# A change to a kernel

A Trainium2 kernel in raw Bass. Each change is traced through the code before it is run; then its result is given, and at the end why.

## The inputs

From the reference program:

~~~python
D_MODEL = 1024
BATCH = 1
SEQ = 512
DEPTH = 1
CHUNK = 64
QBLOCK = 128
PEER_BLOCK = 128
D_MIX = D_MODEL
SSD_WIDTH = D_MIX // 2
SSD_HEAD_DIM = 64
SSD_HEADS = SSD_WIDTH // SSD_HEAD_DIM
SSD_GROUPS = 2
SSD_HPG = SSD_HEADS // SSD_GROUPS
SSD_STATE = 128
SSD_CONV = 4
SSD_CONV_CH = SSD_WIDTH + 2 * SSD_GROUPS * SSD_STATE
DIFF_WIDTH = D_MIX - SSD_WIDTH
DIFF_HEAD_DIM = 64
DIFF_HEADS = DIFF_WIDTH // (2 * DIFF_HEAD_DIM)
ROPE_THETA = 10000.0
IN_WIDTH = SSD_WIDTH + SSD_CONV_CH + SSD_HEADS + 3 * DIFF_WIDTH
PEER_HEADS = 8
PEER_NKEYS = 128
PEER_EXPERTS = PEER_NKEYS * PEER_NKEYS
PEER_TOPK = 16
PEER_QDIM = 256
PEER_HALF = PEER_QDIM // 2
PLE_DIM = 256
EPS = 1e-6
kernel_name = "hybrid_ssd_diffattn_peer_block"
~~~

The reference program's inputs, by name, type and shape:

~~~text
x: float32 [1, 512, 1024]
p: float32 [1, 1, 512, 256]
positions: int32 [1, 512]
norm_mix_g: float32 [1, 1024]
w_in: float32 [1, 1024, 3080]
conv_w: float32 [1, 4, 1024]
conv_b: float32 [1, 1024]
dt_bias: float32 [1, 8]
a_log: float32 [1, 8]
d_skip: float32 [1, 8]
ssd_norm_g: float32 [1, 512]
q_norm_g: float32 [1, 64]
k_norm_g: float32 [1, 64]
lam_vecs: float32 [1, 4, 64]
diff_norm_g: float32 [1, 128]
w_out: float32 [1, 1024, 1024]
norm_ffn_g: float32 [1, 1024]
peer_wq: float32 [1, 1024, 2048]
peer_k1: float32 [1, 128, 128]
peer_k2: float32 [1, 128, 128]
peer_u: float32 [1, 16384, 1024]
peer_v: float32 [1, 16384, 1024]
ple_proj: float32 [1, 256, 1024]
ple_norm_g: float32 [1, 1024]
ple_gate_norm_g: float32 [1, 1024]
ple_gate_w: float32 [1, 1024, 1024]
~~~

## The kernel

This version passes the check below. Parts that the changes do not touch are left out, as marked.

~~~python
import collections
import functools
import math
from contextlib import ExitStack
import numpy as np
import concourse.bass as bass
from concourse import mybir
F32 = mybir.dt.float32
F32R = mybir.dt.float32r
I32 = mybir.dt.int32
BF16 = mybir.dt.bfloat16
U32 = mybir.dt.uint32
# ... lines 13 to 15 left out
P = 128
T = 512
D = 1024
TB = T // P
DC = D // P
HD = 64
SSD_H, SSD_G, SSD_N, SSD_W = 8, 2, 128, 512
HPG = SSD_H // SSD_G
TAPS = 4
DIFF_H = 4
CHUNK = 64
XBC_C = 1024 // P
PH, NK, TOPK = 8, 128, 16
LISTS = 2 * PH
# ... lines 30 to 49 left out
K_END = 736
# ... lines 51 to 53 left out
C_END = 64
UR = 4
# ... lines 56 to 58 left out
KB = 1024
# ... lines 60 to 64 left out
DT = T - P
# ... lines 66 to 68 left out
XT = 16
XG = P // XT
XK = PAIRS // XG
DS = DT - XT
# ... lines 73 to 79 left out
        self.eng, self.sem, self.count, self.last = eng, sem, {}, None
# ... lines 81 to 84 left out
        self.last = (sem, n)
# ... lines 86 to 100 left out
class Weights:
    WIDTH = 256
    PIECE = 2
    def __init__(self, sb, new_sem, tag, count, raw=None, hi=None, lo=None, first_in_pieces=False):
        self.count, self.pieces = count, DC // self.PIECE if first_in_pieces else 1
        ring = lambda name, dtype: [t[:, i, :, :] for t in [sb(f"{tag}_w_{name}", [P, 2, DC, self.WIDTH], dtype)] for i in range(2)]
        self.raw = raw or ring("raw", F32)
        self.hi = hi or ring("hi", F32R)
        self.lo = lo or ring("lo", F32R)
        self.loaded, self.hi_ready, self.lo_ready = (
            [new_sem(f"{tag}_w_{n}{i}") for i in range(2)] for n in ("loaded", "hi_ready", "lo_ready"))
# ... lines 112 to 123 left out
    def cut_first(self, pool):
        for k in range(self.pieces):
            cs = slice(k * self.PIECE, (k + 1) * self.PIECE)
            pool.wait_ge(self.piece_loaded[k], 16)
            pool.tensor_scalar(self.hi[0][:, cs, :], self.raw[0][:, cs, :], 1.0, 1.0, ALU.mult, ALU.mult).then_inc(self.hi_ready[0], 1)
            pool.wait_ge(self.hi_ready[0], k + 1)
            pool.tensor_tensor(self.lo[0][:, cs, :], self.raw[0][:, cs, :], self.hi[0][:, cs, :].bitcast(F32), ALU.subtract)\
                .then_inc(self.lo_ready[0], 1)
    def load(self, sp, n, src):
        if n >= 2:
            sp.wait_ge(self.lo_ready[n % 2], self.cuts(n - 2))
        sp.dma_start(self.raw[n % 2], src.rearrange("p (c n) -> p c n", c=DC)).then_inc(self.loaded[n % 2], 16)
    def cut_one(self, pool, n):
# ... lines 137 to 140 left out
        pool.tensor_scalar(self.hi[s], self.raw[s], 1.0, 1.0, ALU.mult, ALU.mult).then_inc(self.hi_ready[s], 1)
        pool.wait_ge(self.hi_ready[s], self.cuts(n))
        pool.tensor_tensor(self.lo[s], self.raw[s], self.hi[s].bitcast(F32), ALU.subtract).then_inc(self.lo_ready[s], 1)
# ... lines 144 to 148 left out
    def ready(self, pe, n):
        pe.wait_ge(self.lo_ready[n % 2], self.cuts(n))
        return self.hi[n % 2], self.lo[n % 2]
# ... lines 152 to 162 left out
        last = pe.matmul(out, left(1, d), right(0, d), start=False, stop=closes and final, skip_group_check=shared_bank)
    return last
def turn_blocks(pe, bank, name, made, per_block, src, ident):
    outs = {}
    def turn(t, c):
        if c not in outs:
            outs[c] = bank.take(pe, name, c)
# ... lines 170 to 182 left out
def mixer_tiles():
    out = []
    def add(name, ready, value, ring):
        out.append((name, ready, value, ring))
# ... lines 187 to 230 left out
            add(("csb", t, g), "decay_ready", 2 * t + g + 1, AHEAD_BANKS)
    scan_ahead(0)
    add(("cb", 0), "m_ready", 2, CB_BANK)
    scan_ahead(1)
    for t in range(TB):
        if t + 1 < TB:
            add(("cb", t + 1), "m_ready", 2 * t + 4, CB_BANK)
        add(("y", t), "y_added", t + 1, Y_BANK)
        if t:
            add(("yo", t), "y_ready", t, YO_BANK)
        if t < TB - 1:
            add(("st", t), "state_ready", t + 1, STATE_BANK)
        if t == 0:
            for k in range(Z_EARLY, TB):
                add(("z", TB + k), "z_copied", TB + k - Z_EARLY + 1, AHEAD_BANKS)
        if t + 2 < TB:
            scan_ahead(t + 2)
    for c in range(DC // 2):
        add(("yTs", c), "nT_ready", DC + DC // 2 + c + 1, (4, 5, 6, 7))
    for t in range(TB):
        add(("h", t), "h_ready", t + 1, (t,))
    for t in range(TB):
        add(("h", TB + t), "h_ready", TB + t + 1, FROM_FOUR)
    for c in range(DC):
        add(("hnT", c), "hn_ready", c + 1, FROM_FOUR)
    for f in range(LISTS):
# ... lines 257 to 263 stand in the diff
        self.index, self.place, self.before = {}, {}, {}
        turn, last = collections.Counter(), {}
        for n, (name, ready, value, ring) in enumerate(tiles):
            b = ring[turn[ring] % len(ring)]
            turn[ring] += 1
            self.index[name], self.place[name], self.before[name] = n, b, last.get(b)
            last[b] = (ready, value)
    def end(self, *name):
        return self.done, self.index[name] + 1 - self.skip
    def at(self, *name):
        return self.psum[:, self.place[name], :]
    def take(self, pe, *name):
        if self.before[name]:
            s, v = self.before[name]
            pe.wait_ge(self.sems[s], v)
        return self.at(*name)
    def filled(self, eng, *name):
        eng.wait_ge(self.done, self.index[name] + 1 - self.skip)
        return self.at(*name)
def mixer_and_retrieval(nc, shared, io, h_dram, e_dram, hx_dram):
    h = shared["h"]
    con, cols = shared["con"], shared["cols"]
    hn_hi, hn_lo, scores, hn_at = (shared[k] for k in ("hn_hi", "hn_lo", "scores", "hn_at"))
    hn = (hn_hi, hn_lo)
    N_XBC = 6
    N_PLE = N_XBC + XBC_C // 2
    N_Z = N_PLE + 1
    N_OUT = N_Z + 2
    N_Q = N_OUT + 4
    new_sem = Semaphores(nc)
    with ExitStack() as ctx:
        sb = lambda n, s, d=F32: ctx.enter_context(nc.sbuf_tensor(n, s, d))
        names = ["high_ready", "nT_ready", "x_again", "wdt_hi_ready", "wdt_lo_ready", "conv_done", "dtT_ready", "dtraw_done", "v_ready", "z_copied", "z_ready", "qkT_ready", "xs_ready",
                 "btok_ready", "ncs_ready", "decay_ready", "m_ready", "y_ready", "state_ready", "probs_ready",
                 "attnT_ready", "o_ready", "h_ready", "const_loaded", "dtw_loaded", "pe_tile", "act_line",
                 "dve_line", "sumsq_ready", "root_ready", "xn_ready", "sine_asked", "sine_ready",
                 "qksq_ready", "qksum_ready", "qkroot_ready", "qk_ready", "xbc_ready", "abs_ready", "edt_ready",
                 "dt_asked", "lam_asked", "lam_exp", "xdt_ready", "ecs_ready", "attn_ready", "bias_ready",
                 "fin_sq", "fin_root", "mix_ready", "aexp_ready", "alog_go",
                 "hsq_ready", "hsum_ready", "hroot_ready", "hxn_ready", "hhigh_ready", "hn_ready", "qT_ready", "scores_ready",
                 "k_loaded", "gain_loaded", "h_stored", "row_ready", "late_stored", "con_loaded", "cols_loaded", "p_loaded", "pThi_ready", "pT_ready", "e_ready", "e_stored",
# ... lines 305 to 318 stand in the diff
                              + [(sem["attn_summed"], TB), bank.end("h", TB - 1)]
                              + [(sem["attn_summed"], 2 * TB), bank.end("h", 2 * TB - 1)]
                              + [bank.end("pq", 2 * n + 1) for n in range(LISTS // 2)])
        wdt_at = nc.sbuf_base
        wdt = sb("m_wdt", [P, DC, SSD_H])
        ident16 = nc.alloc_sbuf_tensor_at("m_ident16", [P, P], BF16, offset=wdt_at)
        neg16 = nc.alloc_sbuf_tensor_at("m_neg16", [P, P], BF16, offset=nc.sbuf_base)
        wdt_hi = sb("m_wdt_hi", [P, DC, SSD_H], F32R)
        wdt_lo = sb("m_wdt_lo", [P, DC, SSD_H], F32R)
        rows = sb("m_rows", [P, R_END])
        qx_at = nc.sbuf_base
        nT_hi = sb("m_nT_hi", [P, DC, T], F32R)
        nT_lo = sb("m_nT_lo", [P, DC, T], F32R)
        nT = (nT_hi, nT_lo)
        qx = nc.alloc_sbuf_tensor_at("r_qx", [P, LISTS, T], F32, offset=qx_at)
        mix = h
        at = lambda n, s, kb, d=F32: nc.alloc_sbuf_tensor_at(n, s, d, offset=hn_at + kb * KB)
        zs = at("m_zs", [P, TB, SSD_W], 0)
        v = at("m_v", [P, TB, 512], 8)
        xs = at("m_xs", [P, TB, SSD_W], 16)
        btok = at("m_btok", [P, TB, SSD_G * SSD_N], 24)
        tab = at("m_tab", [P, 4, TB, 2, HD // 2], 28)
        xbcT = at("m_xbcT", [P, XBC_C, T], 32)
        qkT = at("m_qkT", [P, 2 * DIFF_H, T], 48)
        e = at("e_raw", [P, TB, D], 16)
        pin = at("e_p", [P, TB, PLE], 0)
        yd = [at(f"m_yd_{part}", [P, DC // 2, T], 48 + 8 * i, F32R) for i, part in enumerate(("hi", "lo"))]
# ... lines 346 to 354 left out
        pT_hi = nc.alloc_sbuf_tensor_at("e_pT_hi", [P, PC, T], F32R, offset=pT_at)
# ... lines 356 to 361 left out
        pT_lo = nc.alloc_sbuf_tensor_at("e_pT_lo", [P, PC, T], F32R, offset=dec_at)
# ... lines 363 to 387 left out
        qT = lambda hh: qkT[:, hh, :]
        kT = lambda hh: qkT[:, DIFF_H + hh, :]
        units = [(b, hh) for b in range(TB) for hh in range(DIFF_H)]
        block = ctx.enter_context(nc.Block())
        @block.sync
        def _(sp):
# ... lines 394 to 430 left out
            for n in range(2, LISTS // 2):
                weights.load(sp, N_Q + n, io["w_q"][n])
            for n in range(N_Q + LISTS // 2 - 2, N_Q + LISTS // 2):
                sp.wait_ge(weights.lo_ready[n % 2], weights.cuts(n))
                for s in (2 * (n % 2), 2 * (n % 2) + 1):
                    sp.dma_start(u_raw[:, s, :], io["u_t"][s]).then_inc(tile_loaded[s], 16)
            sp.wait_ge(sem["h_stored"], 16 * TB)
            sp.wait_ge(sem["row_ready"], 2)
            sp.dma_start(hx_dram, xn(TB - 1)[P - XT:P, :]).then_inc(sem["late_stored"], 16)
            sp.wait_ge(sem["late_stored"], 16)
        @block.gpsimd
        def _(pool):
# ... lines 443 to 448 left out
            for n in range(2, N_Q + LISTS // 2):
# ... lines 450 to 452 left out
            for s in range(U_FIRST):
                pool.wait_ge(hi_ready[s], 1)
                pool.tensor_tensor(u_lo[:, s, :], u_raw[:, s, :], u_hi[:, s, :].bitcast(F32), ALU.subtract).then_inc(lo_ready[s], 1)
        @block.tensor
        def _(pe):
# ... lines 458 to 461 left out
            def project(n, name, half, t, made=None, cut_in=None, part=None):
                w = (weights.hi[0], weights.lo[0]) if cut_in else weights.ready(pe, n)
                out = (bank.at if part else functools.partial(bank.take, pe))(name, half * TB + t)[:, 0:256]
# ... lines 465 to 469 left out
            for n in range(N_XBC):
                if n == 4:
                    pe.wait_ge(sem["wdt_lo_ready"], 1)
                    out = bank.take(pe, "dtT", 0)
                    wd = (wdt_hi, wdt_lo)
                    tile_done(product(pe, out[0:SSD_H, :], lambda part, d: wd[part][:, d, :], lambda part, d: nT[part][:, d, :]))
                for t in range(TB):
                    project(n, "qkv"[n // 2], n % 2, t, made=(sem["nT_ready"], 0) if n == t == 0 else None,
                            cut_in=weights.lo_ready[0] if n == t == 0 else None)
                    if n == 4 and t == 1:
                        pe.wait_ge(sem["dtT_ready"], 1)
                        out = bank.take(pe, "dt", 0)
# ... lines 482 to 485 left out
            for i in range(2 * DIFF_H):
                out = bank.take(pe, "qkT", i)
                which, hh = i // DIFF_H, i % DIFF_H
                for b in range(TB):
                    last = pe.transpose(out[:, b * P:(b + 1) * P], qn[:, b, which, hh * P:(hh + 1) * P], ident)
                tile_done(last)
            pe.wait_ge(sem["p_loaded"], 16)
            for c in range(PC):
                out = bank.take(pe, "pT", c)
# ... lines 495 to 497 left out
            def score_unit(i):
                b, hh = units[i]
                kend = (b + 1) * P
                pair = [bank.take(pe, "s", i, c) for c in range(2)]
                for c in range(2):
                    rowsl = slice(c * HD, (c + 1) * HD)
                    tile_done(pe.matmul(pair[c][:, 0:kend], qT(hh)[rowsl, b * P:kend], kT(hh)[rowsl, 0:kend], start=True, stop=True))
            def layer_input(j):
# ... lines 506 to 508 left out
                out = bank.take(pe, "e", j)
# ... lines 510 to 515 left out
            def scan_input(c, part):
                w = weights.ready(pe, N_XBC + c // 2)
                out = bank.at("xbc", c) if part else bank.take(pe, "xbc", c)
# ... lines 519 to 533 left out
            for i in range(len(units) + 2):
# ... lines 535 to 538 left out
                if 0 <= i - 1 < len(units):
                    b, hh = units[i - 1]
                    pe.wait_ge(sem["attn_ready"], i)
                    out = bank.take(pe, "aT", i - 1)
# ... lines 543 to 545 left out
                if 0 <= i - 2:
                    b, hh = units[i - 2]
                    pe.wait_ge(sem["attnT_ready"], i - 1)
                    out = bank.take(pe, "o", i - 2)
                    for kb in range(b + 1):
                        last = pe.matmul(out[:, 0:P], attnT[:, i % 2, kb, :], v[:, kb, hh * P:(hh + 1) * P], start=(kb == 0), stop=(kb == b))
# ... lines 552 to 555 left out
            def turn_outputs(name, c0, made, per_block):
                outs = [bank.take(pe, name, c) for c in range(DC // 2)]
# ... lines 558 to 563 left out
            def attn_sums(half, t):
                w = wide(weights.ready(pe, N_OUT + 2 * half))
                out = bank.take(pe, "h", half * TB + t)
# ... lines 567 to 579 left out
            def scan_ahead(t):
                tok = slice(t * P, (t + 1) * P)
                out = bank.take(pe, "xsT", t)
# ... lines 583 to 585 left out
                out = bank.take(pe, "bc", t)
# ... lines 587 to 589 left out
                for g in range(SSD_G):
                    out = bank.take(pe, "csb", t, g)
# ... lines 592 to 597 left out
            def state_products(t):
                tok = slice(t * P, (t + 1) * P)
                out = bank.take(pe, "cb", t)
# ... lines 601 to 603 left out
            def scan_block(t):
# ... lines 605 to 607 left out
                out = bank.take(pe, "y", t)
                for hh in range(SSD_H):
                    last = pe.matmul(out[:, hh * HD:(hh + 1) * HD], Mt[t % 2][:, hh, :], xdt[t % 2][:, hh * HD:(hh + 1) * HD], start=True, stop=True)
                tile_done(last)
                if t:
                    pe.wait_ge(sem["state_ready"], t)
                    out = bank.take(pe, "yo", t)
# ... lines 615 to 617 left out
                if t < TB - 1:
                    pe.wait_ge(sem["btok_ready"], t + 1)
                    pe.wait_ge(sem["xdt_ready"], 2 * t + 2)
                    out = bank.take(pe, "st", t)
# ... lines 622 to 634 left out
                        project(N_Z + 1, "z", 1, k)
                if t + 2 < TB:
                    scan_ahead(t + 2)
                if t == TB - 2:
                    attn_sums(0, 1)
            attn_sums(0, 2)
            turn_outputs("yTs", 0, sem["scan_ready"], SSD_G)
            attn_sums(0, 3)
            for t in range(TB):
                scan_sums(0, t)
            for t in range(TB):
                attn_sums(1, t)
            for t in range(TB):
                scan_sums(1, t)
            turn_blocks(pe, bank, "hnT", sem["hxn_ready"], 1, lambda t, c: xn(t)[:, c * P:(c + 1) * P], ident)
            for f in range(LISTS):
                w = weights.ready(pe, N_Q + f // 2)
                out = bank.take(pe, "pq", f)
                tile_done(product(pe, out, lambda part, d: w[part][:, d, (f % 2) * P:(f % 2 + 1) * P], lambda part, d: hn[part][:, d, :],
                                  made=(sem["hn_ready"], 0) if f == 0 else None))
            pe.wait_ge(sem["k_loaded"], 16)
            pe.wait_ge(sem["qT_ready"], LISTS)
            for i in range(TB * LISTS // 4):
                t, f0 = i // 4, (i % 4) * 4
                out = bank.take(pe, "ps", i)
# ... lines 660 to 665 stand in the diff
            act.wait_ge(sem["eps_set"], 2)
            me.did(act.activation(small[:, 58:59], eps, ACT.Sqrt))
            for t in range(TB):
                act.wait_ge(x_loaded[t], 16)
                me.did(act.activation(mix[:, t, :], x_in[:, t, :], ACT.Square, accum_out=col(ss, t)), sem["sumsq_ready"])
                me.settle()
                me.did(act.activation(col(root, t), col(ss, t), ACT.Sqrt, scale=1.0 / D, bias=eps), sem["root_ready"])
            act.wait_ge(sem["cols_loaded"], 16)
            for c in range(DC):
                src = bank.filled(act, "xT", c)
                me.did(act.activation(nT_hi[:, c, :], src, ACT.Copy, scale=col(cols, C_MIX + c)), sem["high_ready"])
            act.wait_ge(sem["sine_asked"], 1)
            me.did(act.activation(ang[:, 3, :, :], ang[:, 0, :, :], ACT.Sin, scale=0.5), sem["sine_ready"])
            me.did(act.activation(ang[:, 4, :, :], ang[:, 0, :, :], ACT.Sin), sem["sine_ready"])
            for i in range(4 * TB):
                src = bank.filled(act, "qk"[i // (2 * TB)], i % (2 * TB))[:, 0:256]
                if i:
                    act.wait_ge(sem["qksum_ready"], i)
                me.did(act.activation(sqj[:, 0:256], src, ACT.Square), sem["qksq_ready"])
                act.wait_ge(sem["qksum_ready"], i + 1)
                me.did(act.activation(qks[:, 1, i, :], qks[:, 2, i, :], ACT.Sqrt, scale=1.0 / HD, bias=eps), sem["qkroot_ready"])
            me.did(act.copy(dtT, bank.filled(act, "dtT", 0)[0:SSD_H, :]), sem["dtT_ready"])
            act.wait_ge(sem["const_loaded"], 32)
            me.did(act.activation(a_rate, rows[:, R_ALOG:R_ALOG + 8], ACT.Exp), sem["aexp_ready"])
            act.wait_ge(sem["lam_asked"], 1)
# ... lines 691 to 712 left out
            for i in range(len(units) + 2):
                if i < len(units):
                    b, hh = units[i]
# ... lines 716 to 728 left out
                if 0 <= i - 1 < len(units):
                    b, hh = units[i - 1]
# ... lines 731 to 735 left out
                if 0 <= i - 2:
                    b, hh = units[i - 2]
                    src = bank.filled(act, "o", i - 2)
                    me.did(act.activation(qn[:, b, 0, hh * P:(hh + 1) * P], src[:, 0:P], ACT.Copy, scale=red[:, (i - 2) % 8, 6:7]), sem["o_ready"])
# ... lines 740 to 758 left out
            def decays(t):
# ... lines 760 to 768 left out
                for g in range(SSD_G):
# ... lines 770 to 773 left out
                    for r in range(HPG):
                        hh = g * HPG + r
                        me.did(act.activation(decs[t % 2][:, g, r, :], src[:, r * P:(r + 1) * P], ACT.Exp, bias=dts[:, X_NCS, t, hh:hh + 1]))
# ... lines 777 to 813 left out
            for c in range(DC):
                src = bank.filled(act, "hnT", c)
                me.did(act.activation(hn_hi[:, c, :], src, ACT.Copy, scale=col(cols, C_FFN + c)), sem["hhigh_ready"])
            weights.unused(act, N_Q - 1)
            for f in range(LISTS):
                src = bank.filled(act, "pq", f)
                me.did(act.copy(qx[:, f, :], src), sem["qT_ready"])
            for s in range(U_FIRST):
                act.wait_ge(tile_loaded[s], 16)
                act.copy(u_hi[:, s, :], u_raw[:, s, :]).then_inc(hi_ready[s], 1)
        @block.vector
        def _(dve):
# ... lines 826 to 887 left out
            DT = lambda i: dts[:, i, :, :]
# ... lines 889 to 914 left out
            def convolve(c):
# ... lines 916 to 918 left out
                for k in (2, 1, 0):
                    s = 3 - k
                    step(dve.scalar_tensor_tensor(xbcT[:, c, s:T], src[:, 0:T - s], tap(k), xbcT[:, c, s:T], ALU.mult, ALU.add),
                         sem["conv_done"] if k == 0 else None)
            def find_maxima(i):
                b, hh = units[i]
# ... lines 925 to 931 left out
            def combine(i):
                b, hh = units[i]
# ... lines 934 to 951 left out
            for t in range(TB):
                for hh in range(DIFF_H):
                    me.did(dve.scalar_tensor_tensor(mix[:, t, SSD_W + hh * P:SSD_W + (hh + 1) * P], qn[:, t, 0, hh * P:(hh + 1) * P],
                                                    col(rstdq, 8 + DIFF_H * t + hh), rows[:, R_DG:R_DG + P], ALU.mult, ALU.mult),
                           sem["mix_ready"] if hh == DIFF_H - 1 else None)
# ... lines 957 to 1017 left out
            me.did(dve.reciprocal(shared["e_rstd"][:, 0:TB], rootq[:, 24:28]))
# ... lines 1019 to 1029 left out
                        me.did(dve.tensor_scalar(xn(t), h[:, t, :], hst[:, 3, t:t + 1], None, ALU.mult), sem["hxn_ready"])
            dve.wait_ge(sem["e_stored"], 16 * TB)
            for c in range(DC):
                dve.wait_ge(sem["hhigh_ready"], c + 1)
                me.did(dve.scalar_tensor_tensor(hn_lo[:, c, :], bank.at("hnT", c), col(cols, C_FFN + c), hn_hi[:, c, :].bitcast(F32),
                                                ALU.mult, ALU.subtract), sem["hn_ready"])
            dve.wait_ge(sem["gain_loaded"], 16)
            dve.wait_ge(sem["h_stored"], 16 * TB)
            me.did(dve.tensor_tensor(h[:, TB - 1, :], xn(0), gain, ALU.mult), sem["row_ready"])
            dve.wait_ge(sem["pe_tile"], bank.index[("hnT", DC - 1)] + 1)
            me.did(dve.tensor_tensor(xn(TB - 1), xn(TB - 1), gain, ALU.mult), sem["row_ready"])
            for i in range(TB * LISTS // 4):
                src = bank.filled(dve, "ps", i)
                me.did(dve.tensor_copy(scores[:, i // 4, (i % 4) * 4:(i % 4) * 4 + 4, :], src.rearrange("p (l k) -> p l k", k=NK)),
                       sem["scores_ready"])
    new_sem.free()
def experts_and_embedding(nc, new_sem, shared, io, act_dram, gate_dram, h_dram, e_dram, hx_dram, xi_dram, xa_dram, out):
    con, hn_hi, hn_lo, scores, h = (shared[k] for k in ("con", "hn_hi", "hn_lo", "scores", "h"))
    hn_row = h[:, TB - 1, :]
    OPS = 5 * LISTS + 3 + 2 * len(BLOCKS) + 5 * PH + 2 + 6 + 4
    n_steps = NK
    turns = n_steps // UR
    n_body = DT // (8 * STEP_TOK)
    LOOP_C = LOOP_A + 8 * n_body
    OUTS = 2 * (TB - 1)
    with ExitStack() as ctx:
# ... lines 1056 to 1063 stand in the diff
        rows_known, dots_ready, w0_gelu = S("rows_known"), S("dots_ready"), S("w0_gelu")
        dve_line, hn_copied = S("dve_line"), S("hn_copied")
        ones_set, hx_loaded, x_known, x_stored, x_loaded = (S(n) for n in ("ones_set", "hx_loaded", "x_known", "x_stored", "x_loaded"))
        x_gelu, xa_stored, xa_back, x_weighted = (S(n) for n in ("x_gelu", "xa_stored", "xa_back", "x_weighted"))
        exp_ready, found_ready, all_turned, ids_ready = (S(n) for n in ("exp_ready", "found_ready", "all_turned", "ids_ready"))
# ... lines 1069 to 1075 stand in the diff
        turned = [psum[:, bank, 0:DT] for bank in (2, 6, 3)]
        iota_ps = psum[:, 6, DT:512]
        outs = [psum[:, o, :] for o in (2, 3, 6, 7, 0, 1)]
        raw_at = nc.sbuf_base
        lo_at = raw_at + 2 * UR * D * 4
        sb("s_tiles", [P, 3 * UR * D])
        raw, hi, lo = (shared[k] for k in ("raw", "hi", "lo"))
        assert raw_at == shared["ring_at"]
        more_at = nc.sbuf_base
        more_row = sb("s_more_row", [P, 1, D])
        acts = sb("s_acts", [P, UR, DT])
        w_at = nc.sbuf_base
        w_hi = sb("s_whi", [P, 2, UR, DT], F32R)
        w_lo = sb("s_wlo", [P, 2, UR, DT], F32R)
        late_rows = nc.alloc_sbuf_tensor_at("s_late_rows", [P, U_RING - TB, D], F32, offset=w_at + UR * DT * 4)
        hn_x = nc.alloc_sbuf_tensor_at("s_hn_x", [P, D], F32, offset=w_at)
        x_ids = nc.alloc_sbuf_tensor_at("s_x_ids", [P, PAIRS], U32, offset=w_at + D * 4)
        rows = [h[:, s, :] for s in range(TB - 1)] + [more_row[:, 0, :]] + [late_rows[:, s, :] for s in range(U_RING - TB)]
        gtile_at = nc.sbuf_base
        gtile = sb("s_gtile", [P, 2, NK, GT])
        work = gtile[:, :, :, :].rearrange("p a i t -> p a (i t)")
        match = [work[:, 0, 0:PH * FIRST * n].rearrange("p (h k c) -> p h k c", h=PH, k=FIRST) for n in (CAND_FIRST, CAND)]
        after_match = work[:, 0, PH * FIRST * CAND:]
        top = after_match[:, 0:PAIRS].rearrange("p (h k) -> p h k", h=PH)
        idi = after_match[:, 2 * PAIRS:4 * PAIRS].rearrange("p (j n) -> p j n", j=2).bitcast(I32)
        expert = psum[:, 2, 3 * PAIRS:4 * PAIRS].bitcast(I32)
        cut = {}
        at = 0
        for name, n in (("s_cur", LISTS * NK), ("best", LISTS * TOPK), ("bestf", LISTS * TOPK)):
            cut[name] = work[:, 1, at:at + n]
            at += n
        for name, bank, at_col, n in (("left", 2, 0, PAIRS), ("leftf", 2, PAIRS, PAIRS), ("cand0", 3, 0, PH * CAND),
                                      ("cand1", 6, 0, PH * CAND), ("cid", 7, 0, PH * CAND), ("posf", 2, 2 * PAIRS, PAIRS)):
            cut[name] = psum[:, bank, at_col:at_col + n]
        assert at <= NK * GT and PH * FIRST * CAND + 4 * PAIRS <= NK * GT
        assert PAIRS * 4 <= 512 and PH * CAND <= 512 and P <= 512 - DT
        s_cur = cut["s_cur"].rearrange("p (l k) -> p l k", l=LISTS)
        best, bestf = (cut[n].rearrange("p (l k) -> p l k", l=LISTS) for n in ("best", "bestf"))
# ... lines 1114 to 1116 left out
        vrows = nc.alloc_sbuf_tensor_at("s_vrows", [P, UR, D], F32, offset=shared["hn_at"])
# ... lines 1118 to 1131 left out
        x_acts = sb("s_x_acts", [P, XT])
# ... lines 1133 to 1136 left out
        besti = sb("s_besti", [P, LISTS, TOPK], U32)
# ... lines 1138 to 1140 left out
        hn_at, scores_at = shared["hn_at"], shared["hn_at"] + 32 * KB
        at = lambda name, shape, offset, dtype=F32: nc.alloc_sbuf_tensor_at(name, shape, dtype, offset=offset)
        W = [P, DC, Weights.WIDTH]
        e = at("e_e", [P, TB, D], hn_at)
        g_weights = Weights(
            sb, new_sem, "e", 4,
            raw=[at(f"e_w_raw{i}", W, hn_at + (16 + 8 * i) * KB)[:, :, :] for i in range(2)],
            hi=[at("e_w_hi0", W, gtile_at + 16 * KB, F32R)[:, :, :], at("e_w_hi1", W, scores_at, F32R)[:, :, :]],
            lo=[at("e_w_lo0", W, gtile_at + 24 * KB, F32R)[:, :, :], at("e_w_lo1", W, scores_at + 8 * KB, F32R)[:, :, :]])
        gain = at("e_gain", [P, D], more_at)
        junk = at("e_junk", [P, D], scores_at + 16 * KB)
        nT_hi = at("e_nT_hi", [P, DC, T], raw_at, F32R)
        nT_lo = at("e_nT_lo", [P, DC, T], lo_at, F32R)
# ... lines 1154 to 1157 left out
        cols, e_rstd = shared["cols"], shared["e_rstd"]
# ... lines 1159 to 1166 left out
        bank = Banks(psum, tiles, sem, sem["pe_tile"], skip=8)
# ... lines 1168 to 1170 left out
        block = ctx.enter_context(nc.Block())
        @block.sync
        def _(sp):
            def store_acts(step, s, turn):
                sp.wait_ge(act_ready[s], turn)
                sp.dma_start(act_dram[step], acts[:, s, :]).then_inc(act_stored[s], 16)
            def load_value(g, s):
                sp.wait_ge(lo_ready[s], g + turns)
                sp.dma_start(raw[:, s, :], io["v_t"][g * UR + s]).then_inc(tile_loaded[s], 16)
# ... lines 1180 to 1186 left out
            def load_scores(it, s):
                sp.wait_ge(lo_ready[s], it)
                sp.dma_start(raw[:, s, :], io["u_t"][it * UR + s]).then_inc(tile_loaded[s], 16)
                store_acts(it * UR + (s - UR), s, it)
            for g in range(XG):
                sp.dma_start(hn_x[g * XT:(g + 1) * XT, :], hx_dram).then_inc(hx_loaded, 16)
            sp.wait_ge(ones_set, 1)
            with sp.Fori(1, turns - 1) as it:
                for s in range(UR):
                    load_scores(it, s)
# ... lines 1197 to 1200 left out
            for s in range(UR):
                sp.wait_ge(act_stored[s], 16)
# ... lines 1203 to 1205 left out
            for s in range(UR):
                load_value(0, s)
                if s == 1:
                    for k in range(UR):
                        sp.wait_ge(act_stored[k], 16 * 2)
                    load_weights(1, 1, 0)
                store_acts(n_steps - UR + s, s, turns)
            for s in range(UR):
                sp.wait_ge(act_stored[s], 16 * turns)
# ... lines 1215 to 1245 left out
        def _(pool):
            pair_no = 0
            def low_part(n):
                s, it = n % UR, n // UR
                pool.wait_ge(hi_ready[s], it + 1)
                reached(pool, tile_used[s], it)
                pool.tensor_tensor(lo[:, s, :], raw[:, s, :], hi[:, s, :].bitcast(F32), ALU.subtract).then_inc(lo_ready[s], 1)
# ... lines 1253 to 1271 left out
                if n >= U_FIRST:
                    low_part(n)
                while pair_no < due(n):
                    gather()
            assert pair_no == PAIRS + XK
            def gather_values(n):
                k, g = n % UR, n // UR
                reached(pool, vrow_added[k], g)
                pool.indirect_dma_start(vrows[:, k, :], None, v_rows, bass.IndirectOffsetOnAxis(ap=v_row[:, n:n + 1], axis=0),
                                        bounds_check=NK * NK - 1).then_inc(vrow_loaded[k], 16)
            for n in range(UR - 1):
                low_part(n_steps + n)
            pool.wait_ge(tile_used[UR - 1], turns)
            for n in range(UR):
                gather_values(n)
            for n in range(UR, n_steps):
                if n % UR < UR - 1:
                    low_part(n_steps + n)
                gather_values(n)
            for par in range(2):
                pool.wait_ge(wg_ready[par], turns)
            g_weights.cut_one(pool, 0)
            for par in range(2):
                pool.wait_ge(wlo_ready[par], turns // 2)
            for n in range(1, 4):
                g_weights.cut_one(pool, n)
# ... lines 1298 to 1315 stand in the diff
                    score(it, s)
            for n in range(TURN_AT, TURN_AT + 2):
                score(n // UR, n % UR)
            pe.wait_ge(found_ready, 1)
            for j in range(3):
                for t in range(1, TB):
                    last = pe.transpose(turned[j][:, (t - 1) * P:t * P], found[:, t, j, :], ident)
            last.then_inc(all_turned, 1)
            for n in range(TURN_AT + 2, LOOP_A):
                score(n // UR, n % UR)
            def spread_and_score(j):
                for k in range(8):
                    par = k % 2
                    pe.wait_ge(spread_ready[par], 4 * j + k // 2 + 1)
                    for half in range(2):
                        reached(pe, gates_copied[half], 8 * j + k)
                        for n in range(4):
                            last = pe.matmul(psG[:, half, n, :], onehot[:, par, 0, 4 * half + n, :], onehot[:, par, 1, 4 * half + n, :],
                                             start=True, stop=True)
                        last.then_inc(gates_summed[half], 1)
                    score(2 * j + (LOOP_A // UR + k // UR), k % UR)
            spread_and_score(0)
            with pe.Fori(1, n_body) as j:
                spread_and_score(j)
            with pe.Fori(LOOP_C // UR, turns) as it:
                for s in range(UR):
                    score(it, s)
            def sum_values(g, par, turn, first=False, final=False):
                def add(o, s, ww, vv, start=False, stop=False):
                    t, half = o // 2, o % 2
                    return pe.matmul(outs[o], ww[:, par, s, t * P:(t + 1) * P], vv[:, s, half * 512:(half + 1) * 512], start=start, stop=stop)
                if first:
                    pe.wait_ge(whi_ready[par], turn)
                    pe.wait_ge(hi_ready[0], g + (turns + 1))
                    for o in range(OUTS):
                        add(o, 0, w_hi, hi, start=True)
                    pe.wait_ge(lo_ready[0], g + (turns + 1))
                    for o in range(OUTS):
                        add(o, 0, w_hi, lo)
                    pe.wait_ge(wlo_ready[par], turn)
                    for o in range(OUTS):
                        last = add(o, 0, w_lo, hi)
                    last.then_inc(tile_used[0], 1)
                else:
                    pe.wait_ge(wlo_ready[par], turn)
                for s in range(first, UR):
                    pe.wait_ge(lo_ready[s], g + (turns + 1))
                    for o in range(OUTS):
                        add(o, s, w_hi, hi)
                        add(o, s, w_hi, lo)
                        last = add(o, s, w_lo, hi, stop=(final and s == UR - 1))
                        if final and s == UR - 1:
                            last.then_inc(sem["out_done"], 1)
                    if not (final and s == UR - 1):
                        last.then_inc(tile_used[s], 1)
            for half in range(2):
                pe.wait_ge(gates_copied[half], 8 * n_body)
            for s in range(UR - 2, UR):
                pe.wait_ge(act_ready[s], turns)
# ... lines 1375 to 1382 left out
            for n in range(4):
# ... lines 1384 to 1386 left out
                for t in range(TB):
                    sums = bank.at("g", half * TB + t) if later else bank.take(pe, "g", half * TB + t)
# ... lines 1389 to 1393 left out
        def _(act):
            def split(it, s):
                act.wait_ge(tile_loaded[s], 16 * it + 16)
                reached(act, tile_used[s], it)
                reached(act, lo_ready[s], it)
                act.copy(hi[:, s, :], raw[:, s, :]).then_inc(hi_ready[s], 1)
            def gelu(it, s):
                act.wait_ge(tile_used[s], it + 1)
                reached(act, act_stored[s], 16 * it)
                act.activation(acts[:, s, 0:DS], psU[:, s % 2, 0:DS], ACT.Gelu).then_inc(act_ready[s], 1)
# ... lines 1404 to 1406 left out
            with act.Fori(1, EXP_AT // UR) as it:
                for s in range(UR):
                    split(it + (s + 2) // UR, (s + 2) % UR)
                    gelu(it, s)
            for n in range(EXP_AT, LOOP_A):
                if n == EXP_AT + 3:
# ... lines 1413 to 1415 left out
                    act.dma_start(xi_dram.rearrange("(g t) k -> t g k", g=XG), x_ids[P - XT:P, :].rearrange("t (g k) -> t g k", g=XG)).then_inc(x_stored, 16)
# ... lines 1417 to 1446 left out
            def take_back(g):
                act.dma_start(x_acts[g * XK:(g + 1) * XK, :], xa_dram[g * XT:(g + 1) * XT, :].rearrange("t k -> k t"), allow_slow_non_contiguous=True).then_inc(xa_back, 16)
# ... lines 1449 to 1452 left out
            with act.Fori(LOOP_C // UR, turns - 1) as it:
                for s in range(UR):
                    split(it + (s + 2) // UR, (s + 2) % UR)
                    gelu(it, s)
            def high_weights(par, turn, used):
                reached(act, tile_used[UR - 1], used)
# ... lines 1459 to 1499 left out
        def _(dve):
# ... lines 1501 to 1504 left out
            dve.memset(acts[:, :, DS:DT], 1.0).then_inc(ones_set, 1)
# ... lines 1506 to 1514 left out
            def retrieve(t, first_dot, n_dots):
# ... lines 1516 to 1522 left out
                for l in range(LISTS):
                    did(dve.max(best[:, l, 0:8], scores[:, t, l, :]))
                wait()
                for l in range(LISTS):
                    did(dve.max_index(besti[:, l, 0:8], best[:, l, 0:8], scores[:, t, l, :]))
                wait()
                for l in range(LISTS):
                    did(dve.match_replace(s_cur[:, l, :], best[:, l, 0:8], scores[:, t, l, :], LOWEST))
                wait()
                for l in range(LISTS):
                    did(dve.max(best[:, l, 8:16], s_cur[:, l, :]))
                wait()
                for l in range(LISTS):
# ... lines 1536 to 1552 left out
                for hh in range(PH):
                    did(dve.max(top[:, hh, 0:8], cand[0][:, hh, :]))
                wait()
                for hh in range(PH):
                    did(dve.max_index(pos[:, hh, 0:8], top[:, hh, 0:8], cand[0][:, hh, :]))
                for hh in range(PH):
                    did(dve.match_replace(cand[1][:, hh, :], top[:, hh, 0:8], cand[0][:, hh, :], LOWEST))
                wait()
                for hh in range(PH):
                    did(dve.max(top[:, hh, 8:16], cand[1][:, hh, :]))
                wait()
                for hh in range(PH):
                    did(dve.max_index(pos[:, hh, 8:16], top[:, hh, 8:16], cand[1][:, hh, :]))
# ... lines 1566 to 1621 left out
            for step_no in range(8 * n_body):
                if step_no == DS // STEP_TOK:
                    dve.wait_ge(xa_back, 16 * XG)
                    dve.tensor_tensor(pair[:, 1, DS:DT], pair[:, 1, DS:DT], x_acts[:, :], ALU.mult).then_inc(x_weighted, 1)
# ... lines 1626 to 1671 left out
            def low_values(g):
                dve.wait_ge(hi_ready[UR - 1], g + (turns + 1))
                dve.wait_ge(tile_used[UR - 1], g + turns)
                dve.tensor_tensor(lo[:, UR - 1, :], raw[:, UR - 1, :], hi[:, UR - 1, :].bitcast(F32), ALU.subtract).then_inc(lo_ready[UR - 1], 1)
# ... lines 1676 to 1718 left out
            dve.wait_ge(sem["root_ready"], 1)
            step(dve.reciprocal(st[:, 3, :, 0:1], st[:, 2, :, 0:1]), sem["rstd_ready"])
            dve.wait_ge(sem["e_loaded"], 16)
            dve.wait_ge(sem["gain_loaded"], 16)
            for i, (half, t, c0, c1) in enumerate(parts):
                cs = slice(half * 512 + c0, half * 512 + c1)
                g = gate[:, half * TB + t, c0:c1]
                step(dve.scalar_tensor_tensor(e[:, t, cs], e[:, t, cs], col(e_rstd, t), gain[:, cs], ALU.mult, ALU.mult))
                dve.wait_ge(sem["gate_ready"], i + 1)
                step(dve.tensor_tensor(g, g, e[:, t, cs], ALU.mult))
                me.did(dve.tensor_tensor(h[:, t, cs], h[:, t, cs], g, ALU.add), sem["added"])
    new_sem.free()
def block_kernel(nc, io, out):
    act_dram = nc.dram_tensor("act_scratch", [NK, P, DT], F32, kind="Internal").ap()
    gate_dram = nc.dram_tensor("gate_scratch", [DT // GT - KEPT, P, NK, GT], F32, kind="Internal").ap()
    h_dram = nc.dram_tensor("h_scratch", [TB, P, D], F32, kind="Internal").ap()
    e_dram = nc.dram_tensor("e_scratch", [TB, P, D], F32, kind="Internal").ap()
    hx_dram = nc.dram_tensor("late_rows_scratch", [XT, D], F32, kind="Internal").ap()
    xi_dram = nc.dram_tensor("late_ids_scratch", [P, XK], U32, kind="Internal").ap()
    xa_dram = nc.dram_tensor("late_acts_scratch", [P, XK], F32, kind="Internal").ap()
    with ExitStack() as ctx:
        sb = lambda c, n, s, d=F32: c.enter_context(nc.sbuf_tensor(n, s, d))
        shared = {"h": sb(ctx, "h", [P, TB, D]), "con": sb(ctx, "con", [P, K_END]), "cols": sb(ctx, "cols", [P, C_END]),
                  "e_rstd": sb(ctx, "e_rstd", [P, 2 * TB])}
        shared["hn_at"] = nc.sbuf_base
# ... lines 1744 to 1751 stand in the diff
def constants():
    con = np.zeros((P, K_END), np.float32)
    i = np.arange(P)
    con[:, K_ID:K_ID + P] = i[:, None] == i[None, :]
    con[:, K_TRI:K_TRI + P] = i[:, None] <= i[None, :]
    con[:, K_NEG:K_NEG + P] = np.where(i[:, None] > i[None, :], NEG, 0.0)
    con[:, K_IOTA:K_IOTA + P] = i[None, :]
    con[:, K_URO:K_URO + P] = i[None, :] < CHUNK
    con[:, K_NRO:K_NRO + CHUNK] = NEG
    con[:, K_INV:K_INV + HD // 2] = 1.0 / (10000.0 ** (np.arange(0, HD, 2) / HD)).astype(np.float32)
    return con
def by_feature(g):
    g = np.asarray(g)
    n = g.shape[0] // P
    return np.ascontiguousarray(g.reshape(n, P, -1).transpose(1, 0, 2).reshape(P, -1))
def half_tiles(w, order):
    rows = D // 2
    return np.ascontiguousarray(np.stack([by_feature(w[d * rows:(d + 1) * rows, c * 512:(c + 1) * 512]) for c in range(2) for d in order]))
def weight_tiles(w, width=Weights.WIDTH):
    return np.ascontiguousarray(np.stack([by_feature(w[:, a:a + width]) for a in range(0, w.shape[1], width)]))
def kernel(**inputs):
    from concourse import bacc
    from concourse.bass_utils import run_bass_kernel_spmd
    a = {k: np.asarray(v) for k, v in inputs.items()}
    one = {k: v[0] for k, v in a.items() if k not in ("x", "positions")}
# ... lines 1777 to 1781 left out
    arrays = {
        "x": a["x"][0], "positions": a["positions"].reshape(TB, P).T, "p": one["p"][0],
        "consts": constants(),
        "rows": np.ascontiguousarray(np.broadcast_to(line, (P, R_END))),
        "cols": np.concatenate([by_feature(one["norm_mix_g"][:, None]), by_feature(one["norm_ffn_g"][:, None]),
                                by_feature(one["ple_gate_norm_g"][:, None]), by_feature(one["conv_w"].T),
# ... lines 1788 to 1792 left out
        "keys": np.concatenate([one["peer_k1"].T, one["peer_k2"].T], axis=1),
# ... lines 1794 to 1804 left out
    out = nc.dram_tensor("out_h", (T, D), F32, kind="ExternalOutput").ap()
    block_kernel(nc, io, out)
    r = run_bass_kernel_spmd(nc, [arrays], core_ids=[0])
    return r.results[0]["out_h"].reshape(1, T, D)
~~~

## The check

Each version is built for the chip and then run in the instruction-level simulator with its race detector on. The run must end, and the outputs must be finite and agree with the reference within bounds. A version can fail by a data race, a semaphore race, a deadlock, NaN or inf, wrong values, a read of memory that it has not written, or a refusal by the build. The simulator fills memory that was never written with NaN and refuses most reads of bytes that still belong to an earlier tile.

## Change 1, to the kernel above

~~~diff
--- before.py
+++ after.py
@@ -257,7 +257,18 @@
         add(("pq", f), "qT_ready", f + 1, FROM_FOUR)
     for i in range(TB * LISTS // 4):
         add(("ps", i), "scores_ready", i + 1, FROM_FOUR)
+    add(("u", 0), "scores_ready", TB * LISTS // 4, (0,))
     return out
+def score_products(pe, out, hi, lo, hn, lo_ready):
+    hn_hi, hn_lo = hn
+    dense = lambda t, d: t[:, d, P:P + DS]
+    for d in range(DC):
+        pe.matmul(out, hi[:, d * P:(d + 1) * P], dense(hn_hi, d), start=(d == 0), stop=False)
+        pe.matmul(out, hi[:, d * P:(d + 1) * P], dense(hn_lo, d), start=False, stop=False)
+    pe.wait_ge(*lo_ready)
+    for d in range(DC):
+        last = pe.matmul(out, lo[:, d * P:(d + 1) * P], dense(hn_hi, d), start=False, stop=(d == DC - 1))
+    return last
 class Banks:
     def __init__(self, psum, tiles, sems, done, skip=0):
         self.psum, self.sems, self.done, self.skip = psum, sems, done, skip
@@ -305,14 +316,14 @@
                  "scan_ready", "eps_set", "ssd_sums", "ssd_root", "o_squared", "e_sums", "e_root", "mask_set", "attn_summed", "gated", "y_added"]
         sem = {n: new_sem("m_" + n) for n in names}
         x_loaded = [new_sem(f"m_x_loaded{t}") for t in range(TB)]
-        psum = ctx.enter_context(nc.psum_tensor("m_psum", [P, 8, 512], F32))
+        psum = shared["psum"]
         bank = Banks(psum, mixer_tiles(), sem, sem["pe_tile"])
         ring_at = nc.sbuf_base
         weights = Weights(sb, new_sem, "m", N_Q + LISTS // 2, first_in_pieces=True)
         u_raw, u_hi, u_lo = (nc.alloc_sbuf_tensor_at(f"u_{n}", [P, UR, D], d, offset=ring_at + 16 * KB * i)
                              for i, (n, d) in enumerate((("raw", F32), ("hi", F32R), ("lo", F32R))))
         shared["raw"], shared["hi"], shared["lo"], shared["ring_at"] = u_raw, u_hi, u_lo, ring_at
-        tile_loaded, hi_ready, lo_ready = (shared[k] for k in ("tile_loaded", "hi_ready", "lo_ready"))
+        tile_loaded, hi_ready, lo_ready, tile_used = (shared[k] for k in ("tile_loaded", "hi_ready", "lo_ready", "tile_used"))
         weights.last_products([bank.end(name, half * TB + TB - 1) for name in "qkv" for half in range(2)]
                               + [bank.end("xbc", 2 * n + 1) for n in range(XBC_C // 2)] + [bank.end("e", 2 * TB - 1)]
                               + [bank.end("z", half * TB + TB - 1) for half in range(2)]
@@ -660,6 +671,8 @@
                 for j in range(4):
                     last = pe.matmul(out[:, j * NK:(j + 1) * NK], qx[:, f0 + j, t * P:(t + 1) * P], keys[:, j % 2, :], start=True, stop=True)
                 tile_done(last)
+            pe.wait_ge(hi_ready[0], 1)
+            score_products(pe, bank.take(pe, "u", 0)[:, 0:DS], u_hi[:, 0, :], u_lo[:, 0, :], hn, (lo_ready[0], 1)).then_inc(tile_used[0], 1)
         @block.scalar
         def _(act):
             me = Line(act, sem["act_line"])
@@ -1056,8 +1069,8 @@
         sb = lambda n, s, d=F32: ctx.enter_context(nc.sbuf_tensor(n, s, d))
         S = lambda n: new_sem("s_" + n)
         ring = lambda n, k: [S(f"{n}{i}") for i in range(k)]
-        tile_loaded, hi_ready, lo_ready = (shared[k] for k in ("tile_loaded", "hi_ready", "lo_ready"))
-        tile_used, act_ready, act_stored = (ring(n, UR) for n in ("tile_used", "act_ready", "act_stored"))
+        tile_loaded, hi_ready, lo_ready, tile_used = (shared[k] for k in ("tile_loaded", "hi_ready", "lo_ready", "tile_used"))
+        act_ready, act_stored = (ring(n, UR) for n in ("act_ready", "act_stored"))
         spread_ready, gates_summed, gates_copied = (ring(n, 2) for n in ("spread_ready", "gates_summed", "gates_copied"))
         gates_stored = ring("gates_stored", 2)
         row_loaded, dotted = ring("row_loaded", U_RING), ring("dotted", U_RING)
@@ -1069,7 +1082,7 @@
         in_loaded, wg_ready, whi_ready, wlo_ready = (ring(n, 2) for n in ("in_loaded", "wg_ready", "whi_ready", "wlo_ready"))
         vrow_loaded, vrow_added = ring("vrow_loaded", UR), ring("vrow_added", UR)
         h0_loaded, h_loaded, h_added = S("h0_loaded"), S("h_loaded"), S("h_added")
-        psum = ctx.enter_context(nc.psum_tensor("s_psum", [P, 8, 512], F32))
+        psum = shared["psum"]
         psU = psum[:, 0:2, 0:DT]
         psG = psum[:, 2:4, :].rearrange("p a (n k) -> p a n k", k=P)
         hn_dot = psum[:, 4:6, :].rearrange("p a n -> p (a n)")
@@ -1298,18 +1311,10 @@
         @block.tensor
         def _(pe):
             def score(it, s):
-                def add(uu, d, hh, start=False, stop=False):
-                    return pe.matmul(psU[:, s % 2, 0:DS], uu[:, s, d * P:(d + 1) * P], hh[:, d, P:T - XT], start=start, stop=stop)
                 pe.wait_ge(hi_ready[s], it + 1)
                 reached(pe, act_ready[(s + 2) % UR], it + (1 if s >= 2 else 0))
-                for d in range(DC):
-                    add(hi, d, hn_hi, start=(d == 0))
-                    add(hi, d, hn_lo)
-                pe.wait_ge(lo_ready[s], it + 1)
-                for d in range(DC):
-                    last = add(lo, d, hn_hi, stop=(d == DC - 1))
-                last.then_inc(tile_used[s], 1)
-            for s in range(UR):
+                score_products(pe, psU[:, s % 2, 0:DS], hi[:, s, :], lo[:, s, :], (hn_hi, hn_lo), (lo_ready[s], it + 1)).then_inc(tile_used[s], 1)
+            for s in range(1, UR):
                 score(0, s)
             with pe.Fori(1, TURN_AT // UR) as it:
                 for s in range(UR):
@@ -1744,8 +1749,9 @@
         shared["hn_hi"] = sb(ctx, "hn_hi", [P, DC, T], F32R)
         shared["hn_lo"] = sb(ctx, "hn_lo", [P, DC, T], F32R)
         shared["scores"] = sb(ctx, "scores", [P, TB, LISTS, NK])
+        shared["psum"] = ctx.enter_context(nc.psum_tensor("psum", [P, 8, 512], F32))
         of_experts = Semaphores(nc)
-        for name in ("tile_loaded", "hi_ready", "lo_ready"):
+        for name in ("tile_loaded", "hi_ready", "lo_ready", "tile_used"):
             shared[name] = [of_experts(f"s_{name}{i}") for i in range(UR)]
         mixer_and_retrieval(nc, shared, io, h_dram, e_dram, hx_dram)
         experts_and_embedding(nc, of_experts, shared, io, act_dram, gate_dram, h_dram, e_dram, hx_dram, xi_dram, xa_dram, out)
~~~

### Trace

1. The diff, hunk by hunk.
- Hunk 1: `mixer_tiles` gains tile `("u", 0)` on ring `(0,)`, so PSUM bank 0, listed last; a new helper `score_products` holds the 24 score matmuls and the wait on `lo_ready`.
- Hunk 2: the mixer's `m_psum` becomes `shared["psum"]`; the mixer fetches `tile_used` from `shared`.
- Hunk 3: at the end of the mixer's TensorE program, a wait `hi_ready[0] >= 1`, `score_products` into bank 0 columns `0:DS`, and an increment of `tile_used[0]`.
- Hunk 4: the experts block takes `tile_used` from `shared` instead of making `s_tile_used*`.
- Hunk 5: `s_psum` becomes `shared["psum"]`.
- Hunk 6: `score` calls `score_products`; the first loop runs `s` from 1, so `score(0, 0)` is gone.
- Hunk 7: `block_kernel` allocates `psum` [128, 8, 512] once and creates `tile_used` in `of_experts`.

2. Shapes. `DT = 512 - 128 = 384`, `DS = 384 - 16 = 368`. The old moving slice was `P:T - XT` = 128:496; the new one is `P:P + DS` = 128:496. The output is 368 fp32 columns, inside one bank. The flags match the old code: `start` only on d = 0 of the first loop, `stop` on d = 7 of the `lo` loop. `hi[:, s, :]` is a 2-D view and `[:, d*P:(d+1)*P]` names the same bytes as `uu[:, s, d*P:(d+1)*P]`. Both operands are F32R in SBUF, as before. `DS` in the mixer's TensorE function is the module constant; the local `DT = lambda` lives in the VectorE function only.

3. Names. The old semaphores were `S("tile_used0")` = `s_tile_used0` from the same `Semaphores` object; the new ones are `s_tile_used0..3` from `of_experts`, and the old creation is removed. The count and names are unchanged, only created earlier, so four more are live during the mixer. `Banks.__init__` reads `self.sems` only in `take`, through `before`, so the entry for "u" adds no new semaphore name. It is appended last, so no index of another tile moves.

4. Bank 0 in the mixer: is an earlier reader still on it? `bank.take(pe, "u", 0)` waits on `before`, the last tile placed on bank 0. The later tiles ("h", 4..7), "hnT", "pq", "ps" use `FROM_FOUR`, whose definition is left out. If it excludes bank 0, the last tile is `("h", 0)` on ring `(0,)` and the wait is `h_ready >= 1`; if it includes bank 0, the wait is that tile's own ready semaphore, such as `scores_ready`. `last[b]` records every placement regardless of ring, so the wait covers the latest tile in either case, and each earlier tile was covered by the `take` of its successor. The group's `start=True` clears only bank 0's bits; the Trainium skill, PSUM — Partial Sum Buffer, gives the zero region as the one 2 KiB bank, and no group is open there at this point. VectorE meanwhile copies "ps" tiles; any on bank 0 is ordered by `before`, the others lie in other banks.

5. Stationary operand `u_hi[:, 0, :]`. ScalarE writes it: `act.copy(u_hi[:, s, :], u_raw[:, s, :]).then_inc(hi_ready[s], 1)` for s in `range(U_FIRST)`, after `tile_loaded[s] >= 16`. The new `pe.wait_ge(hi_ready[0], 1)` orders the read. `U_FIRST` is left out; the loops exist in the passing code and `if n >= U_FIRST: low_part(n)` complements them, so slot 0 is cut in the mixer for any value of 1 or more. `u_lo[:, 0, :]` is written by GpSimd with `.then_inc(lo_ready[s], 1)`, and `score_products` waits `lo_ready[0] >= 1` before the `lo` loop. These are the same tensors as `shared["hi"]`, `shared["lo"]`.

6. Aliasing with the weight ring. `u_hi` sits at `ring_at + 16 KB`, on `m_w_hi` (2 × 8 × 256 × 4 = 16 KB); slot 0 covers the first 4 KB, inside `hi[0]`; `u_lo` slot 0 lies inside `lo[0]`. Does a weight cut overwrite these after the u cut? GpSimd's cut loop ends at `N_Q + LISTS // 2 - 1` before the u loop, and ScalarE's copy follows `weights.unused(act, N_Q - 1)` and all 16 `qx` copies, each after `bank.filled(act, "pq", f)`. No writer of those bytes remains in the mixer, and all "pq" products have finished. The new access is a read only.

7. Deadlock. TensorE waits on `hi_ready[0]`. ScalarE needs the "pq" tiles, issued earlier on TensorE, and `tile_loaded[0]`, whose DMA waits directly on `weights.lo_ready` from GpSimd. GpSimd's u loop needs `hi_ready`. None of them waits on a TensorE instruction after the new wait. VectorE's last copies need the "ps" tiles, already issued. No cycle forms.

8. Moving operand `hn_hi`, `hn_lo`, columns 128:496. The first "pq" product carries `made=(sem["hn_ready"], 0)` and reads all eight chunks, so TensorE has already waited for them; `hn_ready` follows VectorE's wait on `hhigh_ready`. After that, the printed VectorE lines write `h[:, TB-1, :]`, `xn(TB-1)` and `scores`; these writes already ran without a wait on the "pq" products that read `hn`, so they do not touch `hn`. `qx` aliases `nT`, not `hn`.

9. Counts in the experts block. Old: `score(0, 0)` raised `tile_used[0]` to 1. New: it is 1 on entry. `gelu(0, 0)` waits `tile_used[0] >= 1` and reads `psU[:, 0, 0:DS]`, bank 0 of the same tensor, the bytes of step 4. The increment sits on the last matmul, and the Trainium skill, TensorE: Matmul & The Clock Gate, states that matmuls finish in program order. `score(0, 2)` writes bank 0 after `act_ready[0] >= 1`, so after that gelu. `score(1, 0)` waits `hi_ready[0] >= 2` and raises `tile_used[0]` to 2, which `gelu(1, 0)` awaits; the last trip gives 32 = `turns`. `split(1, 0)` waits `tile_used[0] >= 1` before overwriting `hi`. The removed call took with it only waits on `hi_ready[0]`, `lo_ready[0]` and `act_ready[2]` at 0. Every increment of `tile_used[0]` in the score phase stays on TensorE.

10. Does bank 0 survive between the blocks? The experts' early PSUM users are banks 2, 3, 6, 7 (`cut`, `turned`, `iota_ps`, `expert`), 4 and 5 (`hn_dot`), and 1 for `score(0, 1)`. `outs` first reaches bank 0 in `sum_values`, after `act_ready` at `turns`. Lines 1404 to 1406, the first gelu calls, and 1501 to 1504 are left out. With one tensor for both blocks, the read is under the writer's name. `hi_ready` and `lo_ready` already carry their counts across the boundary through `of_experts`, and `new_sem.free()` in the mixer frees only its own object, so `tile_used` keeps its 1.

11. Space. PSUM holds one 16 KiB-per-partition tensor, replacing two that lived in turn. SBUF is untouched, so `assert raw_at == shared["ring_at"]` holds.

12. Weighing. No step found a fault. The riskiest new access is the cross-block read of bank 0 by `gelu(0, 0)`, closed by `act.wait_ge(tile_used[s], it + 1)` against the increment on the last matmul and by the shared `psum` tensor; next is the write into bank 0, closed by the `before` wait in `bank.take`. The forecast is a pass.

Verdict before the run: it passes the check (chance of passing: 85 in 100).

### Result

The version passed the check.

## Why change 1 passed

A near version read memory that it had not written, or went out of bounds:

~~~text
RuntimeError: Attempt to read data for psum tensor s_psum (id: 2) accessed memory that's potentially conflicting with
  - m_psum (line 319, 
~~~

From that version to this one:

~~~diff
--- before.py
+++ after.py
@@ -317,5 +317,5 @@
         sem = {n: new_sem("m_" + n) for n in names}
         x_loaded = [new_sem(f"m_x_loaded{t}") for t in range(TB)]
-        psum = ctx.enter_context(nc.psum_tensor("m_psum", [P, 8, 512], F32))
+        psum = shared["psum"]
         bank = Banks(psum, mixer_tiles(), sem, sem["pe_tile"])
         ring_at = nc.sbuf_base
@@ -1083,5 +1083,5 @@
         vrow_loaded, vrow_added = ring("vrow_loaded", UR), ring("vrow_added", UR)
         h0_loaded, h_loaded, h_added = S("h0_loaded"), S("h_loaded"), S("h_added")
-        psum = ctx.enter_context(nc.psum_tensor("s_psum", [P, 8, 512], F32))
+        psum = shared["psum"]
         psU = psum[:, 0:2, 0:DT]
         psG = psum[:, 2:4, :].rearrange("p a (n k) -> p a n k", k=P)
@@ -1750,4 +1750,5 @@
         shared["hn_lo"] = sb(ctx, "hn_lo", [P, DC, T], F32R)
         shared["scores"] = sb(ctx, "scores", [P, TB, LISTS, NK])
+        shared["psum"] = ctx.enter_context(nc.psum_tensor("psum", [P, 8, 512], F32))
         of_experts = Semaphores(nc)
         for name in ("tile_loaded", "hi_ready", "lo_ready", "tile_used"):
~~~

The change moves the first score product into the mixer, so bank 0, columns `0:DS` (368 fp32), is written in one block and read in the next by `gelu(0, 0)` through `psU[:, s % 2, 0:DS]`. That hand-over is the weakest place. Two things hold it. Order: `act.wait_ge(tile_used[s], it + 1)` is met by the increment on the last matmul of `score_products`, and `tile_used` is made from `of_experts` in `block_kernel`, before the mixer and outside the mixer's `new_sem.free()`. Ownership: both blocks use `psum = shared["psum"]`, allocated once in `block_kernel`, so the reader names the tensor that the writer wrote.

The near version kept `m_psum` and `s_psum` as separate tensors. Its message reports a read of `s_psum` that conflicts with `m_psum`. The instruction is not named; it is likely the first gelu, since with `score(0, 0)` gone nothing writes bank 0 under `s_psum` first. The deciding rule comes from the message: the simulator refuses most reads of bytes that still belong to an earlier tensor, this one among them. The kernel before the change also had two tensors, and was protected because `score(0, 0)` wrote `psU` under `s_psum` with `start=(d == 0)` before any read. The near version on a chip: not run.

The trace in hindsight. One reason is partly false: step 8 says that VectorE's last writes ran without a wait on the "pq" products, but the writes into `scores` follow `bank.filled(dve, "ps", i)`, and TensorE issues the "ps" products after the "pq" products. Those writes miss `hn` because `scores` is a separate tensor, so the conclusion of step 8 stands. Step 10 decided it, with "the read is under the writer's name", together with step 9's count of `tile_used[0]` at 1 on entry and 32 = `turns` at the end. Steps 4, 5, 6, 8 and 10 rested partly on left-out lines: `FROM_FOUR`, `U_FIRST`, the body of `weights.unused`, the place of `xn`, and the first gelu calls. The pass settles, for the simulator's run, that bank 0 is free when ("u", 0) is taken, that slot 0 is cut in the mixer, and that `tile_used` keeps its count across the blocks."}

To carry over. When a producer moves into an earlier block and its PSUM result is read in a later one, check that both blocks use the same tensor allocation and that the semaphore carrying the order outlives the first block.
